# A change to a kernel

A Trainium2 kernel in raw Bass. Each change is traced through the code before it is run; then its result is given, and at the end why.

## The inputs

From the reference program:

~~~python
D_MODEL = 1024
BATCH = 1
SEQ = 128
DEPTH = 2
DEC_BATCH = 1
DEC_SEQ = 256
PAST_LEN = 128
GRID_W = 64
HEAD_DIM = 64
A_HEADS = 4
A_KV = 2
WINDOW = 128
B_HEADS = 4
B_KV = 2
Q_BLOCK = 128
ROPE_THETA = 10000.0
ROPE_QUARTER = HEAD_DIM // 4
SSM_HEADS = 8
SSM_HEAD_DIM = 64
D_SSM = SSM_HEADS * SSM_HEAD_DIM
SSM_GROUPS = 2
SSM_STATE = 64
CONV_W = 3
CHUNK = 128
XBC_DIM = D_SSM + 2 * SSM_GROUPS * SSM_STATE
D_MIX = A_HEADS * HEAD_DIM + B_HEADS * HEAD_DIM + D_SSM
IN_SIZES = (A_HEADS * HEAD_DIM, A_KV * HEAD_DIM, A_KV * HEAD_DIM,
            B_HEADS * HEAD_DIM, B_KV * HEAD_DIM, B_KV * HEAD_DIM,
            D_SSM, XBC_DIM, 2 * SSM_HEADS)
D_IN = (A_HEADS + 2 * A_KV + B_HEADS + 2 * B_KV) * HEAD_DIM + D_SSM + XBC_DIM + 2 * SSM_HEADS
N_EGROUPS = 4
EXPERTS_PER_GROUP = 4
N_EXPERTS = N_EGROUPS * EXPERTS_PER_GROUP
TOP_K_IN_GROUP = 2
D_EXPERT = 256
EPS = 1e-6
kernel_name = 'hymba_prefix_diffusion_step'
f32 = jnp.float32
~~~

The reference program's inputs, by name, type and shape:

~~~text
x_prompt: float32 [1, 128, 1024]
x_sample: float32 [1, 256, 1024]
cache_a_k: float32 [1, 2, 128, 2, 64]
cache_a_v: float32 [1, 2, 128, 2, 64]
cache_b_k: float32 [1, 2, 128, 2, 64]
cache_b_v: float32 [1, 2, 128, 2, 64]
state_ssm_fwd: float32 [1, 2, 8, 64, 64]
state_ssm_bwd: float32 [1, 2, 8, 64, 64]
c: float32 [1, 1024]
c_ctx: float32 [1024]
norm1_g: float32 [2, 1024]
norm2_g: float32 [2, 1024]
final_norm_g: float32 [1024]
w_ada: float32 [2, 1024, 6144]
b_ada: float32 [2, 6144]
w_in: float32 [2, 1024, 2320]
a_sink: float32 [2, 4]
q_norm_g: float32 [2, 64]
k_norm_g: float32 [2, 64]
conv_w: float32 [2, 3, 768]
conv_b: float32 [2, 768]
dt_bias: float32 [2, 2, 8]
a_log: float32 [2, 2, 8]
d_skip: float32 [2, 8]
ssm_norm_g: float32 [2, 512]
w_out: float32 [2, 1024, 1024]
w_router_group: float32 [2, 1024, 4]
b_router_group: float32 [2, 4]
w_router_expert: float32 [2, 1024, 16]
b_router_expert: float32 [2, 16]
w_gate: float32 [2, 16, 1024, 256]
w_up: float32 [2, 16, 1024, 256]
w_down: float32 [2, 16, 256, 1024]
~~~

## The kernel

This version passes the check below. Parts that the changes do not touch are left out, as marked.

~~~python
from contextlib import ExitStack
import numpy as np
import concourse.bass as bass
from concourse import mybir
from concourse.alu_op_type import AluOpType as ALU
ACT = mybir.ActivationFunctionType
F32 = mybir.dt.float32
F32R = mybir.dt.float32r
BF16 = mybir.dt.bfloat16
I32 = mybir.dt.int32
AX = mybir.AxisListType
P = 128
DEPTH, D, SEQ, DEC = 2, 1024, 128, 256
KD = D // P
TILES = (SEQ + DEC) // P
TOK = TILES * P
HD = 64
NH, NKV = 4, 2
SH, SG, DS = 8, 2, 512
XBC, DT = 768, 16
D_IN = 2320
OFF_B, OFF_Z, OFF_XBC, OFF_DT = 512, 1024, 1536, 2304
NG, EPG, FE = 4, 4, 256
NE = NG * EPG
EPS = 1e-6
SCALE = HD ** -0.5
BIG = 1e30
PIECE = 2048
RING = 8
WINDOW = 128
SH1, SC1, G1, SH2, SC2, G2 = (8 * i for i in range(6))
R_N1, R_N2, R_BADA, R_CW, R_CB, R_SG = 0, 8, 16, 64, 82, 88
N_PROW = 92
T_DTB, T_AL, T_DSK, T_SINK, T_BG, T_BE, T_GQK = 0, 16, 32, 40, 44, 48, 64
N_TAB = T_GQK + 6 * HD
N_PCOL = 2 * N_PROW + 24
AT_TAB = 0
AT_WR = AT_TAB + DEPTH * N_TAB
AT_CV = AT_WR + DEPTH * KD * 20
AT_CK = AT_CV + DEPTH * 2 * 128
AT_H0 = AT_CK + DEPTH * 2 * 128
N_PARAMS = AT_H0 + DEPTH * 2 * 256
names = ["ident", "incl_f", "incl_b", "after", "before", "ones", "iota"]
C_AT = {n: P * i for i, n in enumerate(names)}
C_MASK = P * len(names)
C_COS = C_MASK + 2 * DEC
C_SIN = C_COS + 2 * HD
N_CONST = C_SIN + 2 * HD
def constants():
    k, c = np.arange(P)[:, None], np.arange(P)[None, :]
    t = np.zeros((P, N_CONST), np.float32)
    for n, v in (("ident", k == c), ("incl_f", k <= c), ("incl_b", k >= c), ("after", k > c),
                 ("before", k < c), ("ones", k == k + 0 * c), ("iota", c + 0 * k)):
        t[:, C_AT[n]:C_AT[n] + P] = v
    key = np.arange(DEC)[None, :]
    for b in range(2):
        t[:, C_MASK + DEC * b:C_MASK + DEC * (b + 1)] = np.where(np.abs(key - (b * P + k)) <= WINDOW, 0.0, -BIG)
    quarter = HD // 4
    inv = (10000.0 ** (-np.arange(quarter, dtype=np.float32) / quarter)).astype(np.float32)
    for b in range(2):
        pos = b * P + np.arange(P)
        r, w = (pos // 64).astype(np.float32)[:, None] * inv, (pos % 64).astype(np.float32)[:, None] * inv
        ang = np.concatenate([r, r, w, w], 1)
        sign = np.repeat(np.array([-1, 1, -1, 1], np.float32), quarter)
        t[:, C_COS + HD * b:C_COS + HD * (b + 1)] = np.cos(ang)
        t[:, C_SIN + HD * b:C_SIN + HD * (b + 1)] = np.sin(ang) * sign
    return t
def columns(i):
    def col(v):
        return v.reshape(-1, P).T
    parts = []
    for l in range(DEPTH):
        parts += [col(i[n][l]) for n in ("norm1_g", "norm2_g", "b_ada", "conv_w", "conv_b", "ssm_norm_g")]
    parts += [col(i["final_norm_g"]), col(i["c_ctx"]), col(i["c"][0])]
    return np.ascontiguousarray(np.concatenate(parts, 1))
def parameters(i):
    t = np.zeros((P, N_PARAMS), np.float32)
    tab = t[:, AT_TAB:AT_WR].reshape(P, DEPTH, N_TAB)
    wr = t[:, AT_WR:AT_CV].reshape(P, DEPTH, KD, NG + NE)
    cv = t[:, AT_CV:AT_CK].reshape(P, DEPTH, 2, P)
    ck = t[:, AT_CK:AT_H0].reshape(P, DEPTH, 2, P)
    h0 = t[:, AT_H0:].reshape(P, DEPTH, 2, 2 * P)
    for l in range(DEPTH):
        for name, at in (("dt_bias", T_DTB), ("a_log", T_AL), ("d_skip", T_DSK), ("a_sink", T_SINK),
                         ("b_router_group", T_BG), ("b_router_expert", T_BE)):
            v = i[name][l].reshape(-1)
            tab[:, l, at:at + v.size] = v
        for j in range(6):
            tab[:, l, T_GQK + j * HD:T_GQK + (j + 1) * HD] = i["q_norm_g" if j < NH else "k_norm_g"][l]
        wr[:, l, :, 0:NG] = i["w_router_group"][l].reshape(KD, P, NG).transpose(1, 0, 2)
        wr[:, l, :, NG:] = i["w_router_expert"][l].reshape(KD, P, NE).transpose(1, 0, 2)
        for n, name in enumerate(("cache_a", "cache_b")):
            cv[:, l, n, :] = i[name + "_v"][0, l].reshape(P, NKV * HD)
            ck[:, l, n, :] = i[name + "_k"][0, l].reshape(P, NKV * HD).T
        for d, name in enumerate(("state_ssm_fwd", "state_ssm_bwd")):
            h0[:, l, d, :] = i[name][0, l].reshape(SG, 4, HD, 64).transpose(0, 3, 1, 2).reshape(P, 2 * P)
    t[:, AT_TAB:AT_WR], t[:, AT_WR:AT_CV] = tab.reshape(P, -1), wr.reshape(P, -1)
    t[:, AT_CV:AT_CK], t[:, AT_CK:AT_H0], t[:, AT_H0:] = cv.reshape(P, -1), ck.reshape(P, -1), h0.reshape(P, -1)
    return t
BLOCKS = [(m, t) for m in (1, 2, 0) for t in range(2)]
HEADS = [(m, t, kv, i) for m, t in BLOCKS for i in range(2) for kv in range(NKV)]
PAIRS = len(HEADS) // 2
def head_steps():
    out = []
    for v in range(PAIRS + 4):
        if v < PAIRS:
            out.append(("scores", v))
        if 1 <= v <= PAIRS:
            out.append(("scale", v - 1))
        if 2 <= v < PAIRS + 2:
            out.append(("turn", v - 2))
        if v >= 4 and v % 2 == 0:
            out.append(("values", (v - 4) // 2))
    return out
def moe_steps(p):
    s = [("select", p), ("gather", p)]
    for e in range(NE):
        s.append(("gate_half", p, e))
        if e:
            s += [("split", p, e - 1), ("turn_hid", p, e - 1)]
        s.append(("gu", p, e))
        if e:
            s.append(("down", p, e - 1))
    return s + [("split", p, NE - 1), ("turn_hid", p, NE - 1), ("down", p, NE - 1), ("scatter", p)]
def more_steps():
    return [s for p in range(1, TILES) for s in moe_steps(p)]
def layer_steps(l):
    ada = [("ada", l, t, k) for t in (1, 2) for k in range(KD)]
    ahead = [("ada", l + 1, 0, k) for k in range(KD)] if l + 1 < DEPTH else []
    early = 3 if l else 0
    s = [("norm", 0)] + ada[:early] + [("xbc",)]
    s += [("rows", 0), ("ssm_in", 0), ("prep", 0), ("seg", 0), ("rows", 1), ("ssm_y", 0),
         ("ssm_in", 1), ("turn_qk", 0), ("seg", 1), ("prep", 1), ("rows_last",), ("ssm_y", 1), ("ssm_in", 2),
         ("turn_qk", 1), ("prep", 2), ("seg", 2), ("silu_z",)]
    s += [("ssm_y", 2), ("turn_qk", 2), ("ssm_off", 1), ("ssm_off", 2)]
    heads = head_steps()
    rest = ada[early:8] + [("ada_turn", l, 1)] + ada[8:14]
    done = 0
    for i, h in enumerate(heads):
        s.append(h)
        want = len(rest) * (i + 1) // len(heads)
        s += rest[done:want]
        done = want
    s += [("gate",)] + ada[14:] + [("turn_mix",), ("ada_turn", l, 2), ("wout",), ("norm", 1)] + ahead[:3]
    s += [("router",), ("hrow",)] + ahead[3:6] + [("rank",)] + ahead[6:]
    if ahead:
        s.append(("ada_turn", l + 1, 0))
    return s + moe_steps(0) + [("more",)]
def build(nc, a, a_out):
    PASSES = TILES
    pieces = [("ada", 0, 0, k) for k in range(KD)]
    more_pieces = []
    STEPS = [layer_steps(l) for l in range(DEPTH)]
    for l in range(DEPTH):
        for s in STEPS[l]:
            if s[0] == "xbc":
                pieces += [("xbc", l, i) for i in range(KD // 2)] + [("win", l, k) for k in range(KD)]
            elif s[0] == "ada":
                pieces.append(s)
            elif s[0] == "wout":
                pieces += [("wout", l, i) for i in range(KD // 2)]
            elif s[0] == "gate_half":
                pieces.append(("gate", l, *s[1:]))
            elif s[0] == "gu":
                pieces.append(("up", l, *s[1:]))
            elif s[0] == "down":
# ... lines 167 to 177 left out
    with ExitStack() as ctx:
        def sb(name, shape, dt=F32, c=ctx):
            return c.enter_context(nc.sbuf_tensor(name, shape, dt))[:]
        all_sems = {}
        def sem(name):
            all_sems[name] = ctx.enter_context(nc.semaphore(name))
            return all_sems[name]
        def counter():
            n = [0]
            def more():
                n[0] += 1
                return n[0]
            return more
        xT = sb("xT", [P, KD, TOK])
        with ExitStack() as shared:
            hT = sb("hT", [P, KD, TOK], c=shared)
# ... lines 194 to 198 left out
        pcol = sb("pcol", [P, N_PCOL])
# ... lines 200 to 205 left out
        silu_c = sb("silu_c", [P, KD, 32])
        ada_rows = sb("ada_rows", [P, 512])
        mods = sb("mods", [P, DEPTH, 48, 2])
        amul = sb("amul", [P, DEPTH, 2, KD, 2])
# ... lines 210 to 217 left out
        def c_(name, n=P):
            return const[:, C_AT[name]:C_AT[name] + n]
# ... lines 220 to 223 left out
            xbc = sb("xbc", [P, 6, TOK], c=mix)
# ... lines 225 to 266 left out
        psum = ctx.enter_context(nc.psum_tensor("psum", [P, 8, 512], F32))[:]
# ... lines 268 to 272 left out
        dve_step, act_step, pool_step = (sem(n) for n in ("dve_step", "act_step", "pool_step"))
# ... lines 274 to 278 left out
        dve_steps, act_steps, pool_steps = counter(), counter(), counter()
# ... lines 280 to 298 left out
        def more(key):
            return key[0] in ("selT", "cwg", "xg", "gu", "hidT", "yg", "sc", "gate", "up", "down") and key[2] > 0
        def raised(name, l, p):
            return more_sig[l][name] if p else sig[name]
        def times(name, l, p, n):
            return (p - 1 if p else l) * per[name] + n
        def fill(key, b=None):
            if b is None:
                turn[0] = (turn[0] + 1) % 7
                b = turn[0]
            n_reads, n_fills = (more_reads[key[1]], more_fills[key[1]]) if more(key) else (reads, fills)
            before = n_reads[b]
            n_reads[b] += 1
            n_fills[b] += 1
            uses[key], read_at[key] = (b, n_fills[b]), n_reads[b]
            return read_sem(key), before
        def read_sem(key):
            return (more_read[key[1]] if more(key) else bank_read)[uses[key][0]]
        def full_sem(key):
            return (more_full[key[1]] if more(key) else bank_full)[uses[key][0]]
        def bank(key):
            return psum[:, uses[key][0], :]
        def filled(key):
            return full_sem(key), 1
        def full(key):
            return full_sem(key), uses[key][1]
        def was_read(key):
            return read_sem(key), 1
        def taken(key):
            return read_sem(key), read_at[key]
        def landed(key):
            n = piece_at[key]
            return (more_ring[key[1]] if more(key) else ring_full)[n % RING], 16 * (n // RING + 1)
        def slot(key):
            return ring[:, piece_at[key] % RING, :]
        def used(key):
            if more(key):
                release[key] = (more_used[key[1]], more_used_count[key[1]]())
            else:
                release[key] = (pieces_used, used_count())
            return release[key][0], 1
        def used_with(key, filling):
            release[key] = full(filling)
        def gathered(eng, copy, l, p, t):
            key = ("xg", l, p, t)
            eng.wait_ge(*full(key))
            src = bank(key)
            if p:
                eng.wait_ge(*full(("gu", l, p - 1, NE - 1)))
            copy(xg[:, t, :, :].rearrange("p g s -> p (g s)"), src).then_inc(*was_read(key))
        @block.tensor
        def _(pe):
            ident = c_("ident")
            def ada(l, t, k):
                key = ("ada", l, t)
                pe.wait_ge(*landed(("ada", l, t, k)))
                w = slot(("ada", l, t, k))
                if k == 0:
                    pe.wait_ge(*fill(key, 7))
                for q in range(4):
                    last = pe.matmul(psum[32 * q:32 * q + 32, 7, :], silu_c[:, k, :], w[:, q * 512:(q + 1) * 512],
                                     start=(k == 0), stop=(k == KD - 1), skip_group_check=True,
                                     tile_position=(0, 32 * q))
                if k == KD - 1:
                    last.then_inc(*filled(key))
                    used_with(("ada", l, t, k), key)
                else:
                    last.then_inc(*used(("ada", l, t, k)))
            def ada_turn(l, t):
                pe.wait_ge(*taken(("ada", l, t)))
                pe.wait_ge(*fill(("adaT", l, t), 7))
                for i in range(4):
                    last = pe.transpose(psum[:, 7, i * P:(i + 1) * P], ada_rows[:, i * P:(i + 1) * P], ident)
                last.then_inc(*filled(("adaT", l, t)))
            pe.wait_ge(const_in, 16)
            def sums(key, l, n, base):
                pe.wait_ge(*fill(key))
                dst = bank(key)
                for c in range(KD):
                    if c % 2 == 0:
                        pe.wait_ge(sig["sq"], base + c // 2 + 1)
                    last = pe.matmul(dst[:, 0:TOK], c_("ones"), sq[:, c, :], start=(c == 0), stop=(c == KD - 1))
                last.then_inc(*filled(key))
            pe.wait_ge(setup_dve, 1)
            sums(("ss", 0, 0), 0, 0, 0)
            pe.wait_ge(siluc_ready, 1)
            for k in range(KD):
                ada(0, 0, k)
            ada_turn(0, 0)
            def moe(l, kind, arg):
                if kind == "select":
                    p = arg[0]
                    pe.wait_ge(raised("sel", l, p), times("sel", l, p, 1))
                    for g in range(NG):
                        pe.wait_ge(*fill(("selT", l, p, g)))
                        dst = bank(("selT", l, p, g))
                        for m in range(TILES):
                            last = pe.transpose(dst[:, m * P:(m + 1) * P], sel[:, m, g, :].bitcast(F32), ident)
# ... lines 397 to 419 left out
                elif kind in ("gate_half", "gu"):
# ... lines 421 to 423 left out
                    if e == 0 and i == 0:
                        for t in range(KD):
                            pe.wait_ge(*taken(("xg", l, p, t)))
                    pe.wait_ge(*landed((name, l, p, e)))
                    w = slot((name, l, p, e)).rearrange("p (t f) -> p t f", t=KD)
                    if i == 0:
# ... lines 430 to 447 left out
                elif kind == "down":
                    p, e = arg
                    g = e // EPG
                    pe.wait_ge(*taken(("hidT", l, p, e)))
                    pe.wait_ge(*landed(("down", l, p, e)))
                    pe.wait_ge(raised("wlo", l, p), times("wlo", l, p, e + 1))
                    w_hi = (down_hi[:, 0:D], down_hi[:, D:])
# ... lines 455 to 484 left out
            for l in range(DEPTH):
                for step in STEPS[l]:
                    kind, arg = step[0], step[1:]
                    if kind == "norm":
                        n = arg[0]
                        if l or n:
                            sums(("ss", l, n), l, n, (2 * l + n) * 4)
                    elif kind == "ada":
                        ada(*arg)
                    elif kind == "ada_turn":
                        ada_turn(*arg)
                    elif kind == "xbc":
                        for c in range(6):
                            pe.wait_ge(*fill(("xbc", l, c)))
                        dsts = [bank(("xbc", l, c)) for c in range(6)]
                        pe.wait_ge(*fill(("dt", l)))
                        dtd = bank(("dt", l))
                        for i in range(KD // 2):
                            pe.wait_ge(*landed(("xbc", l, i)))
                            w = slot(("xbc", l, i))[:, 0:2 * (XBC + DT)].rearrange("p (k n) -> p k n", k=2)
                            for kk in range(2):
                                k = 2 * i + kk
                                pe.wait_ge(sig["h"], per["h"] * l + k + 1)
                                for m in range(TILES):
                                    last = pe.matmul(dtd[:, m * DT:(m + 1) * DT], hT[:, k, m * P:(m + 1) * P],
                                                     w[:, kk, XBC:XBC + DT], start=(k == 0 and m == 0),
                                                     stop=(k == KD - 1), skip_group_check=True)
                                if k == KD - 1:
                                    last.then_inc(*filled(("dt", l)))
                                for c in range(6):
                                    last = pe.matmul(dsts[c][:, 0:TOK], w[:, kk, c * P:(c + 1) * P], hT[:, k, :],
                                                     start=(k == 0), stop=(k == KD - 1))
                                    if k == KD - 1:
                                        last.then_inc(*filled(("xbc", l, c)))
                            if i < KD // 2 - 1:
                                last.then_inc(*used(("xbc", l, i)))
                            else:
                                used_with(("xbc", l, i), ("xbc", l, 5))
                    elif kind == "rows":
                        m = arg[0]
                        for g in range(3):
                            pe.wait_ge(*fill(("row", l, m, g)))
                            dst = bank(("row", l, m, g))
                            for k in range(KD):
                                pe.wait_ge(*landed(("win", l, k)))
                                w = slot(("win", l, k))
                                last = pe.matmul(dst[:, 0:512], hT[:, k, m * P:(m + 1) * P],
                                                 w[:, g * 512:(g + 1) * 512], start=(k == 0), stop=(k == KD - 1))
                            last.then_inc(*filled(("row", l, m, g)))
                    elif kind == "rows_last":
# ... lines 535 to 538 left out
                        for k in range(KD):
                            pe.wait_ge(*landed(("win", l, k)))
                            w = slot(("win", l, k))
                            for g in range(3):
# ... lines 543 to 546 left out
                            if k < KD - 1:
                                last.then_inc(*used(("win", l, k)))
                            else:
                                used_with(("win", l, k), ("row", l, m, 2))
# ... lines 551 to 779 left out
        @block.sync
        def _(sp):
            sp.dma_start(pcol, a["pcol"]).then_inc(pcol_in, 16)
            for half in range(2):
                sp.dma_start(xT[:, 4 * half:4 * half + 4, :], a["xT"][:, 4 * half:4 * half + 4, :]).then_inc(x_in, 16)
            sp.dma_start(const, a["const"]).then_inc(const_in, 16)
            def load(key, full_sem, n):
                dst = ring[:, n % RING, :]
                kind, l, at = key[0], key[1], key[2:]
                if kind == "ada":
                    t, k = at
                    src = a["w_ada"][l, k * P:(k + 1) * P, t * PIECE:(t + 1) * PIECE]
                elif kind == "xbc":
                    src = a["w_in"][l, 2 * at[0] * P:2 * (at[0] + 1) * P, OFF_XBC:D_IN].rearrange(
                        "(k p) n -> p k n", p=P)
                    dst = dst[:, 0:2 * (XBC + DT)].rearrange("p (k n) -> p k n", k=2)
                elif kind == "win":
                    src, dst = a["w_in"][l, at[0] * P:(at[0] + 1) * P, 0:OFF_XBC], dst[:, 0:OFF_XBC]
                elif kind == "wout":
                    src = a["w_out"][l, 2 * at[0] * P:2 * (at[0] + 1) * P, :].rearrange("(k p) n -> p k n", p=P)
                    dst = dst.rearrange("p (k n) -> p k n", k=2)
                elif kind == "down":
                    src = a["w_down"][l, at[1]].rearrange("(f p) n -> p f n", p=P)
                    dst = dst.rearrange("p (f n) -> p f n", f=2)
                else:
                    src = a["w_" + kind][l, at[1]].rearrange("(p t) f -> p (t f)", t=KD)
                sp.dma_start(dst, src).then_inc(full_sem, 16)
            for n, key in enumerate(pieces):
                if n == RING + KD // 2:
                    sp.dma_start(par, a["par"]).then_inc(par_in, 16)
                if n >= RING:
                    sp.wait_ge(*release[pieces[n - RING]])
                load(key, ring_full[n % RING], n)
                l = key[1]
# ... lines 814 to 826 left out
            for c in range(0, KD, 2):
                sp.wait_ge(sig["h"], per["h"] * DEPTH + c + 2)
                sp.dma_start(a_out[0][:, c:c + 2, :], hT[:, c:c + 2, :]).then_inc(y_out, 16)
            sp.wait_ge(y_out, 16 * KD // 2)
            for s in out_sem:
                sp.wait_ge(s, 16 * DEPTH)
        @block.scalar
        def _(act):
            act.wait_ge(pcol_in, 16)
            act.activation(small[:, 0:16], pcol[:, 2 * N_PROW + 8:2 * N_PROW + 24], ACT.Exp, scale=-1.0)\
                .then_inc(setup_act, 1)
            def ada(l, t):
                key = ("ada", l, t)
                act.wait_ge(*full(key))
                src = bank(key)
                act.copy(ada_rows, src).then_inc(*was_read(key))
            def norm(l, n):
                if not (l or n):
                    act.wait_ge(x_in, 32)
                if n:
                    for s in out_sem:
                        act.wait_ge(s, 16 * (l + 1))
                for j in range(4):
                    if l or n:
                        for c in (2 * j, 2 * j + 1):
                            act.wait_ge(*taken(("wout", l, c) if n else ("sc", l - 1, 0, c)))
                    ins = act.activation(sq[:, 2 * j:2 * j + 2, :], xT[:, 2 * j:2 * j + 2, :], ACT.Square)
                    ins.then_inc(sig["sq"], 1)
                key = ("ss", l, n)
                act.wait_ge(*full(key))
                src = bank(key)
                act.activation(src[:, 0:TOK], src[:, 0:TOK], ACT.Ln, bias=eps_col, scale=1.0 / D).then_inc(act_step, 1)
                act.wait_ge(act_step, act_steps())
                act.activation(src[:, 0:TOK], src[:, 0:TOK], ACT.Exp, scale=-0.5).then_inc(sig["rstd"], 1)
            act.wait_ge(setup_dve, 1)
            def moe(l, kind, arg):
                if kind == "select":
                    p = arg[0]
                    if p:
                        act.wait_ge(*full(("sc", l, p - 1, KD - 1)))
                    for g in range(NG):
                        key = ("selT", l, p, g)
                        act.wait_ge(*full(key))
                        src = bank(key)
                        act.copy(selT[:, g, :], src[:, 0:TOK]).then_inc(*was_read(key))
                elif kind == "gather":
                    p = arg[0]
                    for t in range(0, KD, 2):
                        gathered(act, act.copy, l, p, t)
                elif kind == "gu":
                    p, e = arg
                    act.wait_ge(*full(("gu", l, p, e)))
                    src = bank(("gu", l, p, e))
                    if e >= 2:
                        act.wait_ge(*taken(("gu", l, p, e - 2)))
                    act.activation(sg[:, e % 2, :], src[:, 0:FE], ACT.Silu).then_inc(raised("sgl", l, p), 1)
                elif kind == "split":
                    p, e = arg
                    act.wait_ge(*landed(("down", l, p, e)))
                    if e:
                        act.wait_ge(*release[("down", l, p, e - 1)])
                    elif p:
                        act.wait_ge(*full(("sc", l, p - 1, KD - 1)))
                    else:
                        act.wait_ge(*full(("hrow", l, TILES - 1, 1)))
                    for half in range(2):
                        part = slice(half * D, (half + 1) * D)
                        act.copy(down_hi[:, part], slot(("down", l, p, e))[:, part]).then_inc(raised("whi", l, p), 1)
                elif kind == "turn_hid":
                    p, e = arg
                    key = ("hidT", l, p, e)
                    act.wait_ge(*full(key))
                    src = bank(key)
                    act.copy(hidT[:, e % 2, :], src[:, 0:2 * P]).then_inc(raised("hthi", l, p), 1)
                elif kind == "down":
                    p, e = arg
                    if e % EPG == EPG - 1:
                        g = e // EPG
                        for half in range(2):
                            act.wait_ge(*full(("yg", l, p, g, half)))
                            src = bank(("yg", l, p, g, half))
                            act.copy(y_hi[:, g, half * 512:(half + 1) * 512], src).then_inc(raised("yhi", l, p), 1)
            for l in range(DEPTH):
                for step in STEPS[l]:
                    kind, arg = step[0], step[1:]
                    if kind == "norm":
                        norm(l, arg[0])
                        if not (l or arg[0]):
                            ada(0, 0)
                    elif kind == "ada" and arg[2] == KD - 1:
                        ada(arg[0], arg[1])
                    elif kind == "xbc":
                        if l == 0:
                            act.wait_ge(par_in, 16)
                            act.activation(a_exp, tab[:, :, T_AL:T_AL + DT], ACT.Exp).then_inc(setup_act, 1)
                        for c in range(6):
                            act.wait_ge(*taken(("xbc", l, c)))
                            act.activation(xbc[:, c, :], xbc[:, c, :], ACT.Silu).then_inc(sig["xbc_silu"], 1)
                        act.wait_ge(sig["dt_na"], per["dt_na"] * l + 1)
                        ins = act.activation(dtw[:, 1, :], dtw[:, 1, :], ACT.Exp)
                        ins.then_inc(sig["dt_u"], 1)
                        act.wait_ge(sig["dt_u"], per["dt_u"] * l + 1)
                        act.activation(dtw[:, 2, :], dtw[:, 1, :], ACT.Ln, bias=one_col).then_inc(sig["dt_r"], 1)
                    elif kind in ("rows", "rows_last"):
                        m = arg[0] if arg else TILES - 1
                        for g in range(3):
# ... lines 933 to 935 left out
                            if g == 2:
                                act.copy(z[:, m, :], src).then_inc(*was_read(key))
                                continue
                            act.copy(row[:, m, g * 512:g * 512 + 256].rearrange("p (b a d) -> p a b d", a=2, b=2),
                                     src[:, 0:256].rearrange("p (a b d) -> p a b d", a=2, b=2))
                            act.copy(row[:, m, g * 512 + 256:(g + 1) * 512], src[:, 256:512]).then_inc(*was_read(key))
                    elif kind == "prep":
                        m = arg[0]
                        act.wait_ge(sig["bss"], per["bss"] * l + m + 1)
                        act.activation(nrm[:, 8:14], nrm[:, 0:6], ACT.Ln, bias=eps_col, scale=1.0 / HD).then_inc(act_step, 1)
                        act.wait_ge(act_step, act_steps())
                        act.activation(nrm[:, 16:22], nrm[:, 8:14], ACT.Exp, scale=-0.5).then_inc(sig["brs"], 1)
# ... lines 948 to 952 left out
                    elif kind == "turn_qk":
                        m = arg[0]
                        for t in range(2):
                            key = ("qkT", l, m, t)
                            act.wait_ge(*full(key))
                            src = bank(key)[:, 0:3 * P].rearrange("p (c t) -> p c t", c=3)
                            act.copy(qkT[:, 3 * t:3 * t + 3, m * P:(m + 1) * P], src).then_inc(*was_read(key))
                    elif kind == "ssm_in":
                        m = arg[0]
# ... lines 962 to 964 left out
                        if m:
                            act.wait_ge(sig["xd"], per["xd"] * l + m)
                        act.copy(xs, src).then_inc(*was_read(key))
                        key = ("cum", l, m)
                        act.wait_ge(*full(key))
# ... lines 970 to 1038 left out
                    elif kind == "router":
                        key = ("logitsT", l)
                        act.wait_ge(*full(key))
                        src = bank(key)
                        act.copy(lgT, src[0:NG + NE, 0:TOK]).then_inc(*was_read(key))
                        act.wait_ge(sig["ge0"], per["ge0"] * l + 1)
                        act.activation(rt[:, 2, :, :], rt[:, 2, :, :], ACT.Exp).then_inc(sig["ge"], 1)
                        act.wait_ge(sig["ed0"], per["ed0"] * l + 1)
                        act.activation(rt[:, 3, :, 0:1], rt[:, 3, :, 0:1], ACT.Exp).then_inc(sig["ed"], 1)
                    elif kind == "hrow":
                        for m in range(TILES):
                            for half in range(2):
                                act.wait_ge(*full(("hrow", l, m, half)))
                                src = bank(("hrow", l, m, half)).rearrange("p (a t) -> p a t", t=8)
                                dst = h_hi[:, m, :, 64 * half:64 * half + 64].rearrange("p t a -> p a t")
                                act.copy(dst, src).then_inc(sig["hhi"], 1)
                    elif kind == "more":
                        act.wait_ge(sig["flag"], l + 1)
# ... lines 1057 to 1066 left out
        def _(dve):
# ... lines 1068 to 1073 left out
            dve.tensor_copy(mask_b, const[:, C_MASK:C_MASK + 2 * DEC].rearrange("p (b k) -> p b k", b=2))\
                .then_inc(setup_dve, 1)
            dve.memset(silu_c, 0.0).then_inc(dve_step, 1)
            dve.wait_ge(dve_step, dve_steps())
            dve.wait_ge(setup_act, 1)
            ts(small[:, 0:16], small[:, 0:16], 1.0, None, ALU.add).then_inc(dve_step, 1)
            dve.wait_ge(dve_step, dve_steps())
            dve.reciprocal(small[:, 16:32], small[:, 0:16]).then_inc(dve_step, 1)
            dve.wait_ge(dve_step, dve_steps())
            tt(silu_c[:, :, 0:2].rearrange("p k j -> p j k"), pcol[:, 2 * N_PROW + 8:2 * N_PROW + 24].rearrange("p (j k) -> p j k", j=2),
               small[:, 16:32].rearrange("p (j k) -> p j k", j=2), ALU.mult).then_inc(siluc_ready, 1)
            def ada(l, t):
                key = ("adaT", l, t)
                dve.wait_ge(*full(key))
                src = bank(key).rearrange("p (i q j) -> p q i j", i=4, q=4)[:, :, :, 0:2]
                bias = pcol[:, l * N_PROW + R_BADA + 16 * t:l * N_PROW + R_BADA + 16 * (t + 1)]
                tt(mods[:, l, 16 * t:16 * (t + 1), :].rearrange("p (q i) j -> p q i j", q=4), src,
                   bias.rearrange("p (q i) -> p q i", q=4).unsqueeze(3).to_broadcast((P, 4, 4, 2)), ALU.add).then_inc(*was_read(key))
                dve.wait_ge(*taken(key))
                if t != 1:
                    n = t // 2
                    sc = (SC1, SC2)[n]
                    gain = pcol[:, l * N_PROW + (R_N1, R_N2)[n]:l * N_PROW + (R_N1, R_N2)[n] + KD]
                    stt(amul[:, l, n, :, :], mods[:, l, sc:sc + KD, :], 1.0,
                             gain.unsqueeze(2).to_broadcast((P, KD, 2)), ALU.add, ALU.mult).then_inc(dve_step, 1)
                    dve.wait_ge(dve_step, dve_steps())
            ada(0, 0)
            def norm(l, n):
                key = ("ss", l, n)
                dve.wait_ge(sig["rstd"], 2 * l + n + 1)
                dve.wait_ge(*full(key))
                src = bank(key)[:, 0:TOK].unsqueeze(1).to_broadcast((P, 4, TOK))
                for half in range(2):
                    ins = tt(hT[:, 4 * half:4 * half + 4, :], xT[:, 4 * half:4 * half + 4, :], src, ALU.mult)
                    if half:
                        ins.then_inc(*was_read(key))
                        dve.wait_ge(*taken(key))
                    else:
                        ins.then_inc(dve_step, 1)
                        dve.wait_ge(dve_step, dve_steps())
                    for c in range(4 * half, 4 * half + 4):
                        if l == DEPTH:
                            ts(hT[:, c, :], hT[:, c, :], pcol[:, 2 * N_PROW + c:2 * N_PROW + c + 1],
                                           None, ALU.mult).then_inc(sig["h"], 1)
                            continue
                        for j, part in ((0, slice(0, P)), (1, slice(P, TOK))):
                            ins = ts(hT[:, c, part], hT[:, c, part], amul[:, l, n, c, j:j + 1],
                                     mods[:, l, (SH1, SH2)[n] + c, j:j + 1], ALU.mult, ALU.add)
                        ins.then_inc(sig["h"], 1)
            def residual(key, c, l, gate):
                dve.wait_ge(*full(key))
                src = bank(key)
                for j, part in ((0, slice(0, P)), (1, slice(P, TOK))):
                    ins = stt(xT[:, c, part], src[:, part], mods[:, l, gate + c, j:j + 1], xT[:, c, part],
                              ALU.mult, ALU.add)
                ins.then_inc(*was_read(key))
            def rope(m, at):
                x = row[:, m, at:at + 6 * HD]
                cos = const[:, C_COS + HD * (m - 1):C_COS + HD * m]
# ... lines 1133 to 1144 left out
            def first_of(out, eq, scratch, mi):
                iota4 = c_("iota", 4).unsqueeze(1).to_broadcast((P, TILES, 4))
                stt(scratch, eq, -100.0, iota4, ALU.mult, ALU.add).then_inc(dve_step, 1)
                dve.wait_ge(dve_step, dve_steps())
                dve.tensor_reduce(mi, scratch, AX.X, ALU.min).then_inc(dve_step, 1)
                dve.wait_ge(dve_step, dve_steps())
                return tt(out, scratch, mi.to_broadcast((P, TILES, 4)), ALU.is_equal)
            def moe(l, kind, arg):
                if kind == "select":
                    p = arg[0]
                    if p:
                        dve.wait_ge(*full(("xg", l, p - 1, KD - 1)))
                    for m in range(TILES):
                        for g in range(NG):
                            ins = ts(sel[:, m, g, :], c_("iota"), rt[:, 18 + p, m, g:g + 1], None, ALU.is_equal)
                    ins.then_inc(raised("sel", l, p), 1)
                    key = ("cwg", l, p)
                    dve.wait_ge(*full(key))
                    src = bank(key)
                    dve.tensor_copy(cwg.rearrange("p g j -> p (g j)"), src[:, 0:NE]).then_inc(*was_read(key))
                    dve.wait_ge(*taken(key))
                elif kind == "gather":
                    p = arg[0]
                    for t in range(1, KD, 2):
                        gathered(dve, dve.tensor_copy, l, p, t)
                elif kind == "gu":
                    p, e = arg
                    key = ("gu", l, p, e)
                    dve.wait_ge(raised("sgl", l, p), times("sgl", l, p, e + 1))
                    if e >= 2:
                        dve.wait_ge(*full(("hidT", l, p, e - 2)))
                    src = psum[:, uses[key][0], :]
                    stt(hid[:, e % 2, :], sg[:, e % 2, :], cwg[:, e // EPG, e % EPG:e % EPG + 1],
                                      src[:, FE:2 * FE], ALU.mult, ALU.mult).then_inc(*was_read(key))
                elif kind == "split":
                    p, e = arg
                    for half in range(2):
                        part = slice(half * D, (half + 1) * D)
                        w = slot(("down", l, p, e))[:, part]
                        dve.wait_ge(raised("whi", l, p), times("whi", l, p, 2 * e + half + 1))
                        ins = tt(down_lo[half], w, down_hi[:, part].bitcast(F32), ALU.subtract)
                    ins.then_inc(raised("wlo", l, p), 1)
                elif kind == "turn_hid":
                    p, e = arg
                    key = ("hidT", l, p, e)
                    dve.wait_ge(raised("hthi", l, p), times("hthi", l, p, e + 1))
                    tt(hidT_lo[:, e % 2, :], bank(key)[:, 0:2 * P], hidT[:, e % 2, :].bitcast(F32), ALU.subtract)\
                        .then_inc(*was_read(key))
                elif kind == "down":
                    p, e = arg
                    if e % EPG == EPG - 1:
                        g = e // EPG
                        for half in range(2):
                            key = ("yg", l, p, g, half)
                            part = slice(half * 512, (half + 1) * 512)
                            dve.wait_ge(raised("yhi", l, p), times("yhi", l, p, 2 * g + half + 1))
                            tt(y_lo[:, g, part], psum[:, uses[key][0], :],
                                             y_hi[:, g, part].bitcast(F32), ALU.subtract).then_inc(*was_read(key))
                elif kind == "scatter":
                    for c in range(KD):
                        residual(("sc", l, arg[0], c), c, l, G2)
            for l in range(DEPTH):
                for step in STEPS[l]:
# ... lines 1208 to 1463 left out
                    elif kind == "rank":
# ... lines 1465 to 1470 left out
                        ts(flag[:, l:l + 1], rt[:, 5, 0, 0:1], float(P), None, ALU.is_gt).then_inc(sig["flag"], 1)
                        stt(rt[:, 4, :, :], src, 1.0, rt[:, 0, :, :], ALU.add, ALU.mult).then_inc(*was_read(key))
                        dve.wait_ge(*taken(key))
                        for p in range(PASSES):
# ... lines 1475 to 1487 left out
        def _(pool):
# ... lines 1489 to 1491 left out
            for l in range(DEPTH):
                for step in STEPS[l]:
# ... lines 1494 to 1508 left out
                    tt(yx.rearrange("p (h n) -> p h n", h=SH), xh,
                                    tab[:, l, T_DSK:T_DSK + SH].unsqueeze(2).to_broadcast((P, SH, HD)), ALU.mult).then_inc(sig["yx"], 1)
                    if m:
                        pool.wait_ge(*full(("state", l, m - 1)))
# ... lines 1513 to 1521 left out
_WEIGHTS = ["w_ada", "w_in", "w_out", "w_gate", "w_up", "w_down"]
_OUTS = [(P, KD, TOK)] + [(1, DEPTH, SEQ, NKV, HD)] * 4 + [(1, DEPTH, SH, HD, 64)] * 2
def kernel(**inputs):
    import concourse.bacc as bacc
    from concourse.bass_utils import run_bass_kernel_spmd as run
    nc = bacc.Bacc("TRN2", target_bir_lowering=False, num_devices=1)
    host = {n: np.asarray(v) for n, v in inputs.items()}
    arrays = {n: np.ascontiguousarray(host[n]) for n in _WEIGHTS}
    arrays["const"] = constants()
    arrays["pcol"] = columns(host)
    arrays["par"] = parameters(host)
    x = np.concatenate([host["x_prompt"][0], host["x_sample"][0]], 0)
    arrays["xT"] = np.ascontiguousarray(x.T.reshape(KD, P, TOK).transpose(1, 0, 2))
    w = arrays["w_out"].copy()
    w[:, 0:4 * P] = w[:, 0:4 * P].reshape(DEPTH, 2, NKV, 2, HD, D).transpose(0, 1, 3, 2, 4, 5).reshape(DEPTH, 4 * P, D)
    arrays["w_out"] = w
    a = {n: nc.dram_tensor("in_" + n, v.shape, F32, kind="ExternalInput").ap() for n, v in arrays.items()}
    outs = [nc.dram_tensor(f"out_{i}", s, F32, kind="ExternalOutput").ap() for i, s in enumerate(_OUTS)]
    build(nc, a, outs)
    r = run(nc, [{"in_" + n: v for n, v in arrays.items()}], core_ids=[0])
# ... lines 1542 to 1545 left out
~~~

## The check

Each version is built for the chip and then run in the instruction-level simulator with its race detector on. The run must end, and the outputs must be finite and agree with the reference within bounds. A version can fail by a data race, a semaphore race, a deadlock, NaN or inf, wrong values, a read of memory that it has not written, or a refusal by the build. The simulator fills memory that was never written with NaN and refuses most reads of bytes that still belong to an earlier tile.

## Change 1, to the kernel above

~~~diff
--- before.py
+++ after.py
@@ -45,13 +45,15 @@
 C_MASK = P * len(names)
 C_COS = C_MASK + 2 * DEC
 C_SIN = C_COS + 2 * HD
-N_CONST = C_SIN + 2 * HD
+C_AT["quads"] = C_SIN + 2 * HD
+N_CONST = C_AT["quads"] + 2
 def constants():
     k, c = np.arange(P)[:, None], np.arange(P)[None, :]
     t = np.zeros((P, N_CONST), np.float32)
     for n, v in (("ident", k == c), ("incl_f", k <= c), ("incl_b", k >= c), ("after", k > c),
                  ("before", k < c), ("ones", k == k + 0 * c), ("iota", c + 0 * k)):
         t[:, C_AT[n]:C_AT[n] + P] = v
+    t[:, C_AT["quads"]:C_AT["quads"] + 2] = np.arange(P)[:, None] % 32 == np.arange(2)[None, :]
     key = np.arange(DEC)[None, :]
     for b in range(2):
         t[:, C_MASK + DEC * b:C_MASK + DEC * (b + 1)] = np.where(np.abs(key - (b * P + k)) <= WINDOW, 0.0, -BIG)
@@ -148,13 +150,17 @@
     return s + moe_steps(0) + [("more",)]
 def build(nc, a, a_out):
     PASSES = TILES
-    pieces = [("ada", 0, 0, k) for k in range(KD)]
+    pieces = []
     more_pieces = []
     STEPS = [layer_steps(l) for l in range(DEPTH)]
     for l in range(DEPTH):
         for s in STEPS[l]:
             if s[0] == "xbc":
-                pieces += [("xbc", l, i) for i in range(KD // 2)] + [("win", l, k) for k in range(KD)]
+                for i in range(KD // 2):
+                    if l == 0:
+                        pieces += [("first", 0, 2 * i), ("first", 0, 2 * i + 1)]
+                    pieces.append(("xbc", l, i))
+                pieces += [("win", l, k) for k in range(KD)]
             elif s[0] == "ada":
                 pieces.append(s)
             elif s[0] == "wout":
@@ -382,9 +388,30 @@
             pe.wait_ge(setup_dve, 1)
             sums(("ss", 0, 0), 0, 0, 0)
             pe.wait_ge(siluc_ready, 1)
-            for k in range(KD):
-                ada(0, 0, k)
-            ada_turn(0, 0)
+            def first(j):
+                key = ("first", 0, j)
+                pe.wait_ge(*landed(key))
+                w = slot(key).rearrange("p (k n) -> p k n", k=KD)
+                pe.wait_ge(*fill(key, 7))
+                for k in range(KD):
+                    q = k % 4
+                    last = pe.matmul(psum[32 * q:32 * q + 32, 7, 0:2 * P], silu_c[:, k, :], w[:, k, :],
+                                     start=(k < 4), stop=(k >= 4), skip_group_check=True, tile_position=(0, 32 * q))
+                last.then_inc(*filled(key))
+                used_with(key, key)
+            def first_turn(j):
+                pe.wait_ge(*taken(("first", 0, j)))
+                key = ("firstT", 0, j)
+                pe.wait_ge(*fill(key, 7))
+                for i in range(2):
+                    last = pe.matmul(psum[:, 7, 2 * i:2 * i + 2], ada_rows[:, i * P:(i + 1) * P], c_("quads", 2),
+                                     start=True, stop=True, skip_group_check=True)
+                last.then_inc(*filled(key))
+            first(0)
+            first_turn(0)
+            first(1)
+            first_turn(1)
+            first(2)
             def moe(l, kind, arg):
                 if kind == "select":
                     p = arg[0]
@@ -504,6 +531,8 @@
                             w = slot(("xbc", l, i))[:, 0:2 * (XBC + DT)].rearrange("p (k n) -> p k n", k=2)
                             for kk in range(2):
                                 k = 2 * i + kk
+                                if l == 0 and k + 2 < KD:
+                                    first_turn(k + 2)
                                 pe.wait_ge(sig["h"], per["h"] * l + k + 1)
                                 for m in range(TILES):
                                     last = pe.matmul(dtd[:, m * DT:(m + 1) * DT], hT[:, k, m * P:(m + 1) * P],
@@ -514,6 +543,8 @@
                                 for c in range(6):
                                     last = pe.matmul(dsts[c][:, 0:TOK], w[:, kk, c * P:(c + 1) * P], hT[:, k, :],
                                                      start=(k == 0), stop=(k == KD - 1))
+                                    if l == 0 and c == 2 and k + 3 < KD:
+                                        first(k + 3)
                                     if k == KD - 1:
                                         last.then_inc(*filled(("xbc", l, c)))
                             if i < KD // 2 - 1:
@@ -786,7 +817,9 @@
             def load(key, full_sem, n):
                 dst = ring[:, n % RING, :]
                 kind, l, at = key[0], key[1], key[2:]
-                if kind == "ada":
+                if kind == "first":
+                    src = a["first"][at[0]]
+                elif kind == "ada":
                     t, k = at
                     src = a["w_ada"][l, k * P:(k + 1) * P, t * PIECE:(t + 1) * PIECE]
                 elif kind == "xbc":
@@ -912,7 +945,10 @@
                     if kind == "norm":
                         norm(l, arg[0])
                         if not (l or arg[0]):
-                            ada(0, 0)
+                            for j in range(KD):
+                                key = ("first", 0, j)
+                                act.wait_ge(*full(key))
+                                act.copy(ada_rows[:, 0:2 * P], bank(key)[:, 0:2 * P]).then_inc(*was_read(key))
                     elif kind == "ada" and arg[2] == KD - 1:
                         ada(arg[0], arg[1])
                     elif kind == "xbc":
@@ -1097,7 +1133,17 @@
                     stt(amul[:, l, n, :, :], mods[:, l, sc:sc + KD, :], 1.0,
                              gain.unsqueeze(2).to_broadcast((P, KD, 2)), ALU.add, ALU.mult).then_inc(dve_step, 1)
                     dve.wait_ge(dve_step, dve_steps())
-            ada(0, 0)
+            def first(j):
+                key = ("firstT", 0, j)
+                dve.wait_ge(*full(key))
+                src = bank(key)[:, 0:4].rearrange("p (i j) -> p i j", i=2)
+                bias = pcol[:, R_BADA:R_BADA + 2 * KD].rearrange("p (i c) -> p c i", i=2)[:, j, :]
+                mod = mods[:, 0, 0:2 * KD, :].rearrange("p (i c) j -> p c i j", i=2)[:, j, :, :]
+                tt(mod, src, bias.unsqueeze(2).to_broadcast((P, 2, 2)), ALU.add).then_inc(*was_read(key))
+                dve.wait_ge(*taken(key))
+                ts(amul[:, 0, 0, j, :], mods[:, 0, SC1 + j, :], 1.0, pcol[:, R_N1 + j:R_N1 + j + 1], ALU.add, ALU.mult)\
+                    .then_inc(dve_step, 1)
+                dve.wait_ge(dve_step, dve_steps())
             def norm(l, n):
                 key = ("ss", l, n)
                 dve.wait_ge(sig["rstd"], 2 * l + n + 1)
@@ -1116,6 +1162,8 @@
                             ts(hT[:, c, :], hT[:, c, :], pcol[:, 2 * N_PROW + c:2 * N_PROW + c + 1],
                                            None, ALU.mult).then_inc(sig["h"], 1)
                             continue
+                        if not (l or n):
+                            first(c)
                         for j, part in ((0, slice(0, P)), (1, slice(P, TOK))):
                             ins = ts(hT[:, c, part], hT[:, c, part], amul[:, l, n, c, j:j + 1],
                                      mods[:, l, (SH1, SH2)[n] + c, j:j + 1], ALU.mult, ALU.add)
@@ -1529,6 +1577,8 @@
     arrays = {n: np.ascontiguousarray(host[n]) for n in _WEIGHTS}
     arrays["const"] = constants()
     arrays["pcol"] = columns(host)
+    arrays["first"] = np.ascontiguousarray(host["w_ada"][0, :, 0:2 * D].reshape(KD, P, 2, KD, P).transpose(3, 1, 0, 2, 4)
+                                           .reshape(KD, P, PIECE))
     arrays["par"] = parameters(host)
     x = np.concatenate([host["x_prompt"][0], host["x_sample"][0]], 0)
     arrays["xT"] = np.ascontiguousarray(x.T.reshape(KD, P, TOK).transpose(1, 0, 2))
~~~

### Trace

1. Hunks in order.
 - Constants: `C_AT["quads"]`, two columns at the end of `const`, `quads[p, j] = (p % 32 == j)`; `N_CONST` grows by 2 (8 bytes per partition).
 - `pieces`: the eight `("ada", 0, 0, k)` go; two `("first", 0, j)` precede each layer-0 `xbc` piece.
 - PE prologue: `ada(0,0,k)` and `ada_turn(0,0)` become `first(0)`, `first_turn(0)`, `first(1)`, `first_turn(1)`, `first(2)`, all on bank 7.
 - PE `xbc` step: `first_turn(k + 2)` before the `sig["h"]` wait, and `first(k + 3)` after `c == 2`.
 - SP: source `a["first"][j]`.
 - ACT: after `norm(0,0)`, eight copies into `ada_rows[:, 0:256]`.
 - DVE: `ada(0, 0)` goes; `first(c)` inside `norm(0,0)` writes `mods` and `amul` for chunk c.
 - Host: the array `first`, [8, 128, 2048].

2. Host layout. `reshape(KD, P, 2, KD, P)` gives [k, p, i, c, n]; `transpose(3, 1, 0, 2, 4)` gives [c, p, k, i, n]. The slot viewed as `"p (k n) -> p k n", k=KD` has n = 256 = (i, n). Chunk j thus holds shift columns (i = 0) and scale columns (i = 1) of chunk j. This agrees with `SH1 = 0`, `SC1 = 8`.

3. Arithmetic on bank 7. For k = 0..3 `start` is true on quadrant q = k; for k = 4..7 it is false on q = k % 4. The Trainium skill's PSUM page says such a start clears the bank only on the quadrants written, so the four partial sums stay separate, and k = 4..7 add. Row 32q + j holds the sum for conditioning vector j; the other rows are zero because `silu_c` is memset.
 The turn computes `ada_rows[:, i*P:(i+1)*P].T @ quads`, giving [128, 2] = the sum over q. Its i = 1 start clears the bits of i = 0, but i = 0 has finished its only matmul and the data stay. Values are right.

4. DVE operands. `bank(key)[:, 0:4]` as (i, j) matches PE columns 2i + j. `mods` viewed as (i c) at c = j names entries j and 8 + j; `bias` is the same view of `R_BADA`. The `tt` has one PSUM input. Its completion is awaited by `dve.wait_ge(*taken(key))` before `ts` reads `mods`, and `ts` is awaited through `dve_step`. Scalars 1.0 and `pcol[:, R_N1 + j]` give (scale + 1) * gain as before.

5. Is `ada_rows` overwritten while a turn reads it? ACT copies `first` j + 1 after `full`. PE's `fill(("first", 0, j+1), 7)` waits for all earlier reads of bank 7, the DVE read of `firstT` j among them. In the loop `first_turn(2)` precedes `first(3)`, so the same holds, and `fill` closes it.

6. Ring. Order: f0, f1, x0, f2, f3, x1, f4, f5 in slots 0..7, then x2, f6, f7, x3 in slots 0..3. x2 waits f0's release and f6 waits f1's, both from the prologue. f7 waits x0's release, given at the end of k = 1; f7 is consumed at k = 4. x3 waits f2, also in the prologue. `n == RING + KD // 2` = 12 still falls on `("win", 0, 0)`. No cycle from the ring alone.

7. Coverage of the loop: k = 0 turns 2 and fills 3; k = 4 turns 6 and fills 7; k = 5 turns 7. All eight chunks are produced, provided the loop is entered.

8. What stands before that loop? PE after `first(2)` goes to the `xbc` step, since `norm` with l = n = 0 issues nothing there and `early` = 0 for layer 0. It executes
 `for c in range(6): pe.wait_ge(*fill(("xbc", l, c)))` and then `pe.wait_ge(*fill(("dt", l)))`.
 These take banks by `turn[0] = (turn[0] + 1) % 7`. The `ss` fill of the prologue took some bank b; calls with an explicit 7 do not advance `turn`. The six `xbc` fills take b+1 .. b+6 modulo 7, and `dt` takes b+7, which is b again.

9. Value of that wait. `before = n_reads[b]` counts the registered read of `("ss", 0, 0)`, so PE must see that read's increment on `bank_read[b]`. Who gives it? ACT's `norm` changes the `ss` bank in place, and the two instructions that do so increment only `act_step` and `sig["rstd"]`. The increment is DVE's, in `norm`: `if half: ins.then_inc(*was_read(key))`, that is, on the half = 1 multiply.

10. What must DVE do before half = 1? Half = 0 runs its multiply and then `for c in range(0, 4)`, now with `first(c)` in front of each scaling.
 - c = 0: waits `full(("firstT", 0, 0))`, supplied by the prologue.
 - c = 1: `firstT` 1, supplied by the prologue.
 - c = 2: waits `full(("firstT", 0, 2))`. The only producer is `first_turn(2)`, issued at k = 0 inside the `xbc` loop, after the `dt` fill wait.
 So DVE stops at c = 2, before the half = 1 multiply.

11. Could another increment release either side? On bank 7 the fills up to there are f0, T0, f1, T1, f2: five, while `firstT` 2 needs the sixth. On bank b no other fill or read precedes `dt`. ACT, after copying f2, waits for f3, which PE issues only after k = 0, c = 2. SP waits for releases from PE. The cycle is: PE waits for the `ss` read, DVE must reach half = 1, DVE waits for `firstT` 2, PE must pass its wait. It is independent of timing.
 In the old code `ada_turn(0, 0)` supplied all modulation before PE reached those fills, so DVE could finish half = 0 and reach half = 1.

12. The left-out lines hold the semaphore declarations and other steps; the two printed waits, the printed `fill` and the order within `norm` suffice.

13. Weighing. The layout, sums, slots and `ada_rows` reuse all close. The wait on `fill(("dt", 0))` does not: it demands a read that DVE performs only after a chunk that PE produces later. It is met at the first layer on every schedule, before any output. Forecast: the run never finishes, with PE at the `dt` bank wait and DVE at `firstT` 2.

Verdict before the run: it deadlocks (chance of passing: 3 in 100).

### Result

The version deadlocked.

~~~text
DeadlockException: Deadlock detected!
simulate(): machine quiescent with 26 timeline(s) still parked — deadlock:
  core 0 I-114: parked on SemWait { wait: SyncWait { sync_type: semaphore, id: 109, ant_name: Some("bank1_read"), wait_mode: sem_ge_imm, wait_value: Some(1), wait_reg: None }, receive_overhead_ns: 12 }
  core 0 I-12238: parked on SemWait { wait: SyncWait { sync_type: semaphore, id: 128, ant_name: Some("par_in"), wait_mode: sem_ge_imm, wait_value: Some(16), wait_reg: None }, receive_overhead_ns: 8 }
  core 0 I-7152: parked on SemWait { wait: SyncWait { sync_type: semaphore, id: 124, ant_name: Some("pieces_used"), wait_mode: sem_ge_imm, wait_value: Some(1), wait_reg: None }, receive_overhead_ns: 0 }
  core 0 I-7948: parked on SemWait { wait: SyncWait { sync_type: semaphore, id: 107, ant_name: Some("bank7_full"), wait_mode: sem_ge_imm, wait_value: Some(7), wait_reg: None }, receive_overhead_ns: 8 }
[cut]
~~~

## Trying a fix

Steps 8 to 11 found it. `bank1_read` 1 is PE's `dt` fill; `bank7_full` 7 is ACT's wait for chunk 3; `pieces_used` 1 is SP's wait for x0's slot. DVE's line is cut. Both multiplies must precede chunk work.

~~~diff
--- before.py
+++ after.py
@@ -1158,5 +1158,5 @@
                         ins.then_inc(dve_step, 1)
                         dve.wait_ge(dve_step, dve_steps())
-                    for c in range(4 * half, 4 * half + 4):
+                    for c in (range(KD) if half else ()):
                         if l == DEPTH:
                             ts(hT[:, c, :], hT[:, c, :], pcol[:, 2 * N_PROW + c:2 * N_PROW + c + 1],
~~~

Both multiplies need only `rstd` and `xT`, so the `ss` bank is released before `firstT` 2 is awaited. PE then enters the loop, where each turn precedes the matching `sig["h"]` wait, and x0's release lets chunk 7 load. No wait stood between the old halves, so other norms keep their ordering and counts. The remaining risk is a hidden fault in the new matmuls or left-out lines. Chance of passing: 86 in 100.

The patched version passed the check.

The pass confirms that releasing the `ss` bank before chunk 2 ends the deadlock; the patched version was not run on a chip. It cures the fault but orders more than needed, in every `norm`: chunks 0 to 3 are no longer scaled before the second multiply. So the other norms keep their counts but not, as the try said, their ordering. "Both multiplies must precede chunk work" is too strong: `first_turn(0)` and `first_turn(1)` precede the `dt` fill, so chunks 0 and 1 could stay ahead, with the new order kept to the first `norm`.

## Why change 1 failed

The rule comes from the code: `fill` makes PE wait until every earlier read of the bank is counted, and automatic fills cycle through seven banks. A read that such a wait counts must not follow, in DVE's order, a wait for something PE issues after it.

The kernel before the change finished `ada_turn(0, 0)` before these fills. The semaphore cycle holds on every schedule, so a chip would hang too (not run); the Trainium skill's page on debugging hangs lists unsatisfiable waits as a hang cause.

The trace in hindsight. The trace's forecast was right, by the right cause, and steps 8 to 11 decided it. Step 6's claim that f7 waits for x0's release matches SP's park on `pieces_used`. The failing run stopped too early to test the values and layout of steps 2 to 5. The patched version keeps those lines and passed, which bears them out. Step 12 claims slightly too much: the DVE loop that calls `norm` and the starting values of `turn` and `reads` are in left-out lines. The park on `bank1_read` 1 agrees with what the trace took them to be.

To carry over. When a producer is moved from a prologue into a loop, check every bank-reuse wait ahead of that loop: the read it counts must not sit, in the consumer's program order, behind a wait for something the loop produces.
